# A change to a kernel

A Trainium2 kernel in Tile. Each change is traced through the code before it is run; then its result is given, and at the end why.

## The inputs

From the reference program:

~~~python
D_MODEL = 2048
BATCH = 1
SEQ = 1024
DEPTH = 1
DEC_BATCH = 8
DEC_SEQ = 8
PAST_LEN = 8192
PAGE_SIZE = 128
D_A = D_MODEL // 2
HEAD_A = 64
N_HEADS_A = D_A // HEAD_A
LORA_W = 64
LORA_A = 64
D_B = D_MODEL // 4
POOL_WINDOWS = (2, 4, 8, 16)
N_POOL = len(POOL_WINDOWS)
POOL_GC = D_B // N_POOL
POOL_BUF = max(POOL_WINDOWS) - 1
D_C = D_MODEL - D_A - D_B
N_GROUPS_C = 4
GC = D_C // N_GROUPS_C
CHUNK = 128
SHIFT_W = 3 * D_A + LORA_W + LORA_A
SPLIT_SIZES = (SHIFT_W, D_A, D_B, D_B, D_C, D_C, D_C)
SPLIT_IDX = tuple(int(i) for i in np.cumsum(SPLIT_SIZES)[:-1])
D_IN = sum(SPLIT_SIZES)
EPS = 1e-6
GN_EPS = HEAD_A * 1e-5
LN_EPS = 1e-5
kernel_name = "hybrid_rwkv7_pool_chunkgate_decode_step"
F32 = jnp.float32
_first_inputs = setup_inputs
_narrow_inputs = setup_inputs
~~~

The reference program's inputs, by name, type and shape:

~~~text
x_prompt: float32 [1, 1024, 2048]
x_sample: float32 [8, 8, 2048]
state_shift: float32 [1, 8, 3200]
state_wkv: float32 [1, 8, 16, 64, 64]
state_pool: float32 [1, 8, 15, 512]
norm_g: float32 [1, 2048]
final_norm_g: float32 [2048]
w_in: float32 [1, 2048, 6784]
shift_mu: float32 [1, 3200]
w0: float32 [1, 1024]
w_up: float32 [1, 64, 1024]
a0: float32 [1, 1024]
a_up: float32 [1, 64, 1024]
k_k: float32 [1, 1024]
k_a: float32 [1, 1024]
r_k: float32 [1, 16, 64]
lnx_g: float32 [1, 1024]
lnx_b: float32 [1, 1024]
pool_w: float32 [1, 4, 128, 128]
pool_scale: float32 [1, 512]
gmlp_ln_g: float32 [1, 512]
gmlp_ws: float32 [1, 4, 128, 128]
gmlp_b: float32 [1, 4, 128]
w_out: float32 [1, 2048, 2048]
~~~

## The kernel

This version passes the check below. Parts that the changes do not touch are left out, as marked.

~~~python
import math
from contextlib import ExitStack
import concourse.bass as bass
import concourse.tile as tile
from concourse import mybir
from concourse.masks import make_identity
from concourse._compat import with_exitstack
F32 = mybir.dt.float32
F32R = mybir.dt.float32r
BF16 = mybir.dt.bfloat16
AF = mybir.ActivationFunctionType
ALU = mybir.AluOpType
AX = mybir.AxisListType
PSUM = bass.MemoryType.PSUM
DRAM = bass.MemoryType.DRAM
P = 128
DM = 2048
NK = DM // P
SEQ = 1024
BLK = 512
UN = 256
ND = 64
NB = 8
TD = 8
DIN = 6784
SHW = 3200
CT_SH = SHW // P
HC = 0.5 * math.exp(-0.5)
EPS = 1e-6
GN_EPS = 64 * 1e-5
# ... lines 31 to 37 stand in the diff
    ap = ap.unsqueeze(axis)
    shape = list(ap.shape)
    shape[axis] = n
    return ap.broadcast_to(shape)
@with_exitstack
def tile_trunk(
    ctx: ExitStack,
    tc: tile.TileContext,
    x_prompt, x_sample, state_shift, state_wkv, state_pool, norm_g, final_norm_g, w_in,
    shift_mu, w0, w_up, a0, a_up, k_k, k_a, r_k, lnx_g, lnx_b, pool_w, pool_scale,
    gmlp_ln_g, gmlp_ws, gmlp_b, w_out,
    y_prompt, y_sample, p_shift, p_wkv, p_pool, s_shift, s_wkv, s_pool, s_chunk_v,
):
    nc = tc.nc
    sync, act_e, dve, pool_e, pe = nc.sync, nc.scalar, nc.vector, nc.gpsimd, nc.tensor
# ... lines 53 to 59 left out
    drb = ctx.enter_context(tc.tile_pool(name="drb", bufs=2, space=DRAM))
    catd = [drp.tile([NK, P, T], F32, name=f"cat{b}") for b, T in ((0, BLK + ND), (1, BLK))]
    xd = [drp.tile([5, 2, XS], F32, name=f"xd{i}") for i in range(2)]
# ... lines 63 to 67 left out
    maskD = ctile([P, 3, 64], "maskD")
# ... lines 69 to 80 left out
    stT = ctile([P, CT_SH, NB], "stT")
    sS = ctile([P, NB, CT_SH], "sS")
    poolT = ctile([P, 4, 120], "poolT")
    ucar = ctile([P, 4, 15], "ucar")
    sUp = ctile([P, 4, NB, 15], "sUp")
# ... lines 86 to 93 left out
    def norm_scale(pool, x, n):
# ... lines 95 to 100 left out
        pool_e.tensor_scalar(ss[:n], ss[:n], 1.0 / DM, EPS, op0=ALU.mult, op1=ALU.add)
        pool_e.tensor_tensor(ss[:n], ss[:n], neghalf[:n, 0:1], op=ALU.pow)
        return ss
    def norm_apply(x, n, ss, gb):
        dve.scalar_tensor_tensor(x[:n], x[:n], ss[:n], gb[:n], op0=ALU.mult, op1=ALU.mult)
# ... lines 106 to 119 left out
    wcount = [0]
    def wload(src):
        raw = wp.tile([P, BLK + ND], F32, tag="raw", name="raw", bufs=4)
        sync.dma_start(raw[:, :512].rearrange("p (k c) -> p k c", c=src.shape[2]), src)
        return raw
    def whigh(raw, keep=None):
        whi = keep[0] if keep else wp.tile([P, 512], F32R, tag="whi", name="whi", bufs=5)
        act_e.copy(whi, raw[:, :512])
        return whi
    def wlow(raw, whi, eng=None, keep=None):
        wlo = keep[1] if keep else wp.tile([P, 512], F32R, tag="wlo", name="wlo", bufs=5)
        wcount[0] += 1
        eng = eng or (pool_e if wcount[0] % 4 else dve)
        eng.tensor_sub(wlo, raw[:, :512], whi.bitcast(F32))
        return wlo
    def wsplit(src, keep=None):
        raw = wload(src)
        whi = whigh(raw, keep)
        return whi, wlow(raw, whi, None, keep)
    def w_src(i):
        ct, kh = ORDER[i // 4], i % 4
        return w_in[0, kh * 512:(kh + 1) * 512, ct * P:(ct + 1) * P].rearrange("(k p) c -> p k c", p=P)
    class Feed:
        def __init__(self):
            self.raws, self.his, self.parts, self.i = {}, {}, {}, 0
# ... lines 145 to 150 left out
                self.his[i] = whigh(self.raws[i])
        def low(self, i, eng=None):
            self.high(i)
            if i in self.raws and i not in self.parts:
                self.parts[i] = self.his[i], wlow(self.raws[i], self.his[i], eng)
        def piece(self):
            i = self.i
            for j in range(i, i + LS):
                self.low(j)
            self.i += 1
            return self.parts[i]
        def ahead(self, step):
            if step == 0:
                self.high(self.i - 1 + LS)
            elif step == 2:
# ... lines 166 to 172 stand in the diff
        xl = lo[k // 4][:, kk, t0:t1]
        wh = whi[:, kk * P:(kk + 1) * P]
# ... lines 175 to 181 stand in the diff
    def dense(b, ct, hi, lo, feed, part=None):
        assert ORDER[feed.i // 4] == ct
        spans = ((0, UN), (UN, BLK + ND)) if b == 0 else ((0, BLK),)
        ps = [part or psd_tile()] + [psd_tile() for _ in spans[1:]]
        todo = list(zip(spans, ps))[1 if part else 0:]
        steps = 0
        for kh in range(4):
# ... lines 189 to 199 stand in the diff
        return [ps[0][:, :UN], ps[0][:, UN:]]
    MU, W0, A0, KK, KA, RK, LG, LB, PS, GG = 0, 25, 33, 41, 49, 57, 65, 73, 81, 85
    HW0, HA0, HKA, OMHKA, HKK, NKK, HLG, HLB = range(8)
    hi, lo = h1 = act_tiles(0)
    with tc.tile_pool(name="prep", bufs=2) as pp, tc.tile_pool(name="setup", bufs=1) as sp, tc.manual_schedule():
        gb = pp.tile([P, DM], F32, name="gb", bufs=1)
        x5, n5, ss5 = [], [P] * 4 + [ND], []
        for tt, n in enumerate(n5):
            x = pp.tile([P, DM], F32, tag="x", name="x", bufs=5)
# ... lines 209 to 213 left out
            x5.append(x)
# ... lines 215 to 236 left out
        def scale(tt):
            ss5.append(norm_scale(pp, x5[tt], n5[tt]))
        def apply(tt, eng):
            x, n, ss = x5[tt], n5[tt], ss5[tt]
            w = DM if eng is dve else 1024
            dve.scalar_tensor_tensor(x[:n, :w], x[:n, :w], ss[:n], gb[:n, :w], op0=ALU.mult, op1=ALU.mult)
            if w < DM:
                pool_e.tensor_scalar(x[:n, w:], x[:n, w:], ss[:n], None, op0=ALU.mult)
                pool_e.tensor_tensor(x[:n, w:], x[:n, w:], gb[:n, w:], op=ALU.mult)
        def spread(tt, js=range(4)):
            t = slice(tt * P, tt * P + n5[tt])
            for j in js:
                pool, tag = ((pss, "s"), (psd, "d"))[(4 * tt + j) % 2]
                split_rows(x5[tt], n5[tt], pool, tag, j, hi[j][:, :, t], lo[j][:, :, t])
# ... lines 251 to 270 left out
        for k in range(0, 4):
            dense_k(part, hi, lo, k, feed.parts[0], 0, UN)
        for k in range(4, 8):
            dense_k(part, hi, lo, k, feed.parts[1], 0, UN)
        spread(4)
        for k in range(8, 12):
            dense_k(part, hi, lo, k, feed.parts[2], 0, UN)
        for k in range(12, 16):
            dense_k(part, hi, lo, k, feed.parts[3], 0, UN)
        both_halves(f_bm8, [8], bm8, "b")
        both_halves(f_maskA, [64], maskA, "a")
        for s in range(3):
            pool_e.tensor_tensor(
                maskD[:, s, :].rearrange("p (b t) -> p b t", b=8),
                maskP[:, s, :].rearrange("p (b t) -> p b t", b=8),
                bc(bm8, 2, 8), op=ALU.mult)
# ... lines 287 to 298 left out
        pool_e.iota(rcnt, pattern=[[0, 4], [1, 16]], base=1, channel_multiplier=0, allow_small_or_imprecise_dtypes=True)
# ... lines 300 to 339 left out
        for g in range(4):
            dve.tensor_tensor(
                wsD[:, g, :].rearrange("p (b t) -> p b t", b=8),
                bc(pt5[0:64, g * 8:(g + 1) * 8], 1, 8), bc(bm8[0:64], 2, 8), op=ALU.mult)
        def ts(out, in_, s1, s2, o0=ALU.mult, o1=ALU.add):
# ... lines 345 to 350 left out
        ts(der[:, HKK], pcol[:, KK:KK + 8], 0.5, 0.0)
        ts(der[:, NKK], pcol[:, KK:KK + 8], -1.0, 0.0)
# ... lines 353 to 357 left out
    def loader(src, T, hi, lo, pool=None):
        def load(k):
# ... lines 360 to 364 left out
            h_, l_ = hi[k // 4][:, k % 4, :T], lo[k // 4][:, k % 4, :T]
# ... lines 366 to 368 left out
    def gate(ps, n, sl):
        act_e.activation(sl[:, :n], ps[:, :n], AF.Tanh, scale=0.5)
        dve.scalar_tensor_tensor(sl[:, :n], sl[:, :n], 1.0, ps[:, :n], op0=ALU.add, op1=ALU.mult)
    def shift_evac(wk, b, ct, ps, xs, u):
# ... lines 373 to 375 left out
        st(xs[:, 1:UN], ps[u][:, 0:UN - 1], mu, xs[:, 1:UN], o1=ALU.add)
        before = ps[0][:, UN - 1:UN] if u else carry[:, ct:ct + 1]
        st(xs[:, 0:1], before, mu, xs[:, 0:1], o1=ALU.add)
        if n > UN:
            xd_ = xs[:, UN:].rearrange("p (b t) -> p b t", b=NB)
            pd = ps[1][:, UN:].rearrange("p (b t) -> p b t", b=NB)
            st(xd_[:, :, 1:8], pd[:, :, 0:7], mu, xd_[:, :, 1:8], o1=ALU.add)
            st(xd_[:, :, 0], stT[:, ct, :], mu, xd_[:, :, 0], o1=ALU.add)
# ... lines 384 to 386 left out
    def st(out, in0, s, in1, o0=ALU.mult, o1=ALU.mult, eng=None):
        (eng or dve).scalar_tensor_tensor(out, in0, s, in1, op0=o0, op1=o1)
    xcount = [0]
    def rwkv_unit(wk, b, p, u, lora, lw, got, pair_ops):
        dec = b == 0 and u == 1
        rs = [slice(0, 64), slice(64, P)]
        hs = [(0, rs[0], rs[1]), (1, rs[1], rs[0])]
        nch = 5 if dec else 4
        n = nch * 64
        col = lambda base: pcol[:, base + p:base + p + 1]
        dcol = lambda i: der[:, i, p:p + 1]
        c3 = lambda ap: ap[:, :n].rearrange("p (c t) -> p c t", t=64)
        (Q2, XB), lw = pair_ops[u], lw[u]
        xr, xk = got["xr", u], got["xk", u]
# ... lines 401 to 404 left out
        def pair(ap):
            return ap[:, :UN].rearrange("p (c t) -> p c t", t=64)
        def decv(ap):
            return ap[:, UN:UN + ND].rearrange("p (b t) -> p b t", t=8)
        def flat(ap):
            return ap.rearrange("p c t -> p (c t)")
        def ps_s(name):
            return pss.tile([P, 512], F32, tag="s", name=name)
        sq, sqh = tmp("sq"), tmpr("sqh")
        act_e.activation(sq[:, :n], xk[:, :n], AF.Square, scale=col(KK))
        act_e.activation(sqh[:, :n], xk[:, :n], AF.Square, scale=col(KK))
        zw, za = ps_s("zw"), ps_s("za")
        pe.matmul(zw[:, :n], lhsT=lora[0][:, 0, :], rhs=lw[0][:, :n], start=True, stop=False)
        pe.matmul(za[:, :n], lhsT=lora[0][:, 1, :], rhs=lw[1][:, :n], start=True, stop=False)
        pe.matmul(zw[:, :n], lhsT=lora[1][0:64, 0, :], rhs=lw[0][0:64, :n], start=False, stop=True)
        pe.matmul(za[:, :n], lhsT=lora[1][64:128, 1, :], rhs=lw[1][64:128, :n], start=False, stop=True)
        D = wk.tile([P, 4 * 65 + 72], F32, tag="D", name="D")
        Dp = D[:, :260].rearrange("p (c t) -> p c t", t=65)
        Dd = D[:, 260:].rearrange("p (b t) -> p b t", t=9)
# ... lines 424 to 451 stand in the diff
        pool_e.tensor_copy(DC, Dp[:, :, 64])
        if dec:
            DCd = wk.tile([P, NB], F32, tag="DCd", name="DCd", bufs=2)
            pool_e.tensor_copy(DCd, Dd[:, :, 8])
        def recip(c):
# ... lines 457 to 492 stand in the diff
                for h, r, _ in hs:
                    pe.matmul(gps[h][:, c % 4 * P:(c % 4 + 1) * P], lhsT=BE[r, c, h:h + 2, :].rearrange("p a s -> p (a s)"),
                              rhs=KG[r, c, h].rearrange("p a s -> p (a s)"), start=True, stop=True)
        def gview(gps, h, cv):
            w = cv.stop - cv.start
            return gps[h][:, :w * P].rearrange("p (w a t) -> p w a t", w=w, a=2)
        def gmask_n(gps, cv, m):
            for h, r, e in hs:
                dve.tensor_tensor(N[r, cv], gview(gps, h, cv)[r, :, h], bc(m[r, 0], 1, cv.stop - cv.start), op=ALU.mult)
        def gmask_q(gps, cv, m, h):
            r = rs[h]
            dve.tensor_tensor(Q2[r, cv, h, 1 - h], gview(gps, h, cv)[r, :, 1 - h], bc(m[r, 1], 1, cv.stop - cv.start), op=ALU.mult)
        def gmask_k(gps, cv, m, h):
# ... lines 506 to 545 stand in the diff
                m = nch - 2 if not odd else 2
# ... lines 547 to 582 stand in the diff
            tv = Tu[:U, :r * e].rearrange("p (a e) -> p a e", e=e)
            pool_e.tensor_tensor(tv, bc(Xu[:U, 0:r, r], 2, e), bc(Nu[:U, r, r + 1:16], 1, r), op=ALU.mult)
            pool_e.tensor_tensor(Xu[:U, 0:r, r + 1:16], Xu[:U, 0:r, r + 1:16], tv, op=ALU.add)
            if dec and r == 7:
                zp = ps_s("zp")
                for bb in range(NB):
                    pe.transpose(zp[:, bb * 64:(bb + 1) * 64], sti[:, bb].rearrange("p h j -> p (h j)"), ident[:64, :64])
                Zd = wk.tile([P, NB, 64], F32, tag="Zd", name="Zd", bufs=2)
            if dec and r == 9:
                act_e.copy(Zd.rearrange("p b i -> p (b i)"), zp)
            if dec and r == 13:
                t1 = ps_s("t1")
                for bb in range(NB):
# ... lines 596 to 617 stand in the diff
        dve.transpose(flat(XT), flat(X))
        def mm32(lhs, rhs, nm, o0=0, m=64, k0=0, k=64):
            q = ps_s(nm)
            qv = q[:, :nch * 32].rearrange("p (c t) -> p c t", t=32)
            for c in range(nch):
                for h in range(2):
                    r = slice(64 * h + k0, 64 * h + k0 + k)
                    pe.matmul(qv[64 * h + o0:64 * h + o0 + m, c], lhsT=lhs(r, c), rhs=rhs(r, c), start=True, stop=True)
            return qv
        def evens(t, r=slice(None), c=slice(None)):
# ... lines 628 to 654 stand in the diff
        for h, r, _ in hs:
# ... lines 656 to 662 stand in the diff
            cw = [cp[:, i * P:(i + 1) * P].rearrange("p (h i) -> p h i", h=2) for i in range(2)]
            cu = [cp[:, 256 + i * 64:320 + i * 64] for i in range(2)]
            for i, q in enumerate(cs):
                for h in range(2):
                    pe.matmul(cw[i][:, h], lhsT=KG[:, q, h].rearrange("p a t -> p (a t)"), rhs=SV[:, q, h, :], start=True, stop=True)
            Ws = []
            for i, q in enumerate(cs):
                W = wk.tile([P, 64], F32, tag="W", name="W", bufs=3)
                dve.tensor_copy(W[rs[0]], cw[i][rs[0], 0])
                act_e.copy(W[rs[1]], cw[i][rs[1], 1])
                Ws.append(W)
# ... lines 674 to 686 stand in the diff
                for h in range(2):
                    pe.matmul(cz[i][:, h], lhsT=Q2[:, q, h].rearrange("p a t -> p (a t)"), rhs=SV[:, q, h, :], start=True, stop=True)
            if c < 3:
                for h, r, _ in hs:
                    st(SV[r, c + 1, h, :], cz[0][r, h], DC[r, c:c + 1], ZD[r], o1=ALU.add)
                ZD = wk.tile([P, 64], F32, tag="ZD", name="ZD", bufs=2)
                for h, r, _ in hs:
                    act_e.activation(ZD[r], SV[r, c + 1, h, :], AF.Copy, scale=DC[r, c + 1:c + 2])
# ... lines 695 to 701 stand in the diff
        sm = wk.tile([P, 8], F32, tag="sm", name="sm")
        sv = wk.tile([P, 8], F32, tag="sv", name="sv")
        ysq = wk.tile([P, UN + ND], F32, tag="ysq", name="ysq")
        dve.reduce_sum(sm[:, :nch], c3(yc), axis=AX.X)
# ... lines 706 to 717 stand in the diff
        if dec:
# ... lines 719 to 729 stand in the diff
            pe.transpose(zo[:64, :P], Zc[:, p, :], ident)
            zs = wk.tile([64, 2, 64], F32, tag="T1", name="zs")
            act_e.copy(zs.rearrange("p h j -> p (h j)"), zo[:64, :P])
        if dec:
# ... lines 734 to 745 stand in the diff
            for h in range(2):
                sync.dma_start(s_wkv[0, :, 2 * p + h].rearrange("b i j -> i b j"), so[:, :, h, :])
        fp = ps_s("fp")
        for w in range(2):
# ... lines 750 to 756 stand in the diff
                m = nch - 2 if not odd else 2
# ... lines 758 to 770 stand in the diff
        n = UN + ND if dec else UN
        win = 2 << g
        U = wk.tile([P, NU_], F32, tag="xk", name="U", bufs=2)
        pool_e.tensor_copy(U[:, 0:15], ucar[:, g, :])
        act_e.copy(U[:, 15:15 + UN], ps[:, :UN])
        pool_e.tensor_copy(ucar[:, g, :], U[:, UN:UN + 15])
        Ud = U[:, 15 + UN:].rearrange("p (b r) -> p b r", r=23)
        if dec:
            pool_e.tensor_copy(Ud[:, :, 0:15], poolT[:, g, :].rearrange("p (b r) -> p b r", r=15))
            act_e.copy(Ud[:, :, 15:23], ps[:, UN:UN + ND].rearrange("p (b t) -> p b t", t=8))
            pool_e.tensor_copy(sUp[:, g], Ud[:, :, 8:23])
        m = NU_ if dec else 15 + UN
        cur, off, sh = U, 0, 1
        while sh < win:
            nxt = wk.tile([P, NU_], F32, tag="xr", name="sB", bufs=3)
# ... lines 786 to 789 left out
        lo = 0
        if b == 0 and u == 0:
            lo = min(win, 16)
            dve.tensor_tensor(cur[:, 15:15 + lo], cur[:, 15:15 + lo], rcnt[:, g, :lo], op=ALU.mult)
            dve.tensor_tensor(U[:, 15:15 + lo], cur[:, 15:15 + lo], U[:, 15:15 + lo], op=ALU.subtract)
        st(U[:, 15 + lo:15 + UN], cur[:, 15 + lo:15 + UN], 1.0 / win, U[:, 15 + lo:15 + UN], o1=ALU.subtract)
        if dec:
            cd = cur[:, 15 + UN:].rearrange("p (b r) -> p b r", r=23)
            st(Ud[:, :, 15:23], cd[:, :, 15:23], 1.0 / win, Ud[:, :, 15:23], o1=ALU.subtract)
        return [U[:, 15:15 + UN]] + ([Ud[:, :, 15:23]] if dec else []), n
    def in_block(wk, b, hi, lo, feed, part):
# ... lines 801 to 815 stand in the diff
            lraw = wk.tile([P, 2, P], F32, tag="ysq", name="lraw")
            for i, src in enumerate((w_up, a_up)):
                for r in (slice(0, 64), slice(64, P)):
                    sync.dma_start(lraw[r, i, :], src[0, :, p * P:(p + 1) * P])
            yield 6
            lora = [wk.tile([P, 2, P], F32R, tag=f"lora{i}", name=f"lora{i}") for i in range(2)]
            act_e.copy(lora[0], lraw)
            dve.tensor_sub(lora[1], lraw, lora[0].bitcast(F32))
            out += lora
            yield
        def evac(tag, ct, ps, got):
            for u in range(2):
                got[tag, u] = wk.tile([P, UN + ND], F32, tag=tag, name=tag, bufs=3 if tag == "xr" else 2)
                shift_evac(wk, b, ct, ps, got[tag, u], u)
                yield 1
        def evac_gate(ps, got):
            for u in range(2):
                got["sl", u] = wk.tile([P, UN + ND], F32, tag="sl", name="sl", bufs=4)
                gate(ps[u], width(u), got["sl", u])
                yield 1
        loras = [[] for _ in range(9)]
        lw, pair_ops = [], []
        def start(ps):
            for u in range(2):
                n = width(u)
                t = wk.tile([P, UN + ND], F32, tag="xr", name="xr", bufs=3)
                shift_evac(wk, b, 24, ps, t, u)
                yield 1
                act_e.activation(t[0:64, :n], t[0:64, :n], AF.Tanh)
                lt = [wk.tile([P, UN + ND], F32R, name=f"lw{i}{u}") for i in range(2)]
# ... lines 846 to 848 left out
                lw.append(lt)
                yield 1
            for u in range(2):
                nch = width(u) // 64
                Q2 = wk.tile([P, nch, 2, 2, 64], F32, name=f"Q2{u}")
                XB = wk.tile([P, nch, 2, 64], F32, name=f"XB{u}")
                pair_ops.append((Q2, XB))
                for h in range(2):
                    e = slice(64 - 64 * h, P - 64 * h)
                    pool_e.memset(Q2[e, :, h, 1 - h, :], 0.0)
                    pool_e.memset(XB[e, :, h, :], 0.0)
            yield
        ps = dense(b, 24, hi, lo, feed, part)
        later(start(ps), 0 if b == 0 else 8)
        later(lora_load(0, loras[0]), 12)
        tick()
        for p in range(8):
            got = {}
            for base, tag in ((0, "xr"), (8, "xk"), (16, "xv")):
                ps = dense(b, base + p, hi, lo, feed)
                ev = evac(tag, base + p, ps, got)
# ... lines 870 to 876 stand in the diff
            ps = dense(b, 25 + p, hi, lo, feed)
            ev = evac_gate(ps, got)
            later(ev, next(ev))
            tick()
        mixc = {}
        def poolw_load():
            mixc["w"] = wk.tile([P, 4, P], F32, tag="BE", name="poolw")
            sync.dma_start(mixc["w"], pool_w[0].rearrange("g c d -> c g d"))
            yield
        later(poolw_load(), 24)
        def pool_mix(g, u, pl, n, sl):
            mp = pss.tile([P, 512], F32, tag="s", name="mp")
            for v, o in zip(pl, (slice(0, UN), slice(UN, UN + ND))):
                pe.matmul(mp[:, o], lhsT=mixc["w"][:, g, :], rhs=v, start=True, stop=True)
            st(sl[:, :n], mp[:, :n], hps[:, g:g + 1], sl[:, :n])
# ... lines 892 to 894 left out
        def pool_group(g):
            ps = dense(b, 33 + g, hi, lo, feed)
            tick()
            pls = [pool_half(wk, b, g, u, ps[u]) for u in range(2)]
            ps = dense(b, 37 + g, hi, lo, feed)
            for u, (pl, n) in enumerate(pls):
                sl = wk.tile([P, UN + ND], F32, tag="xv", name="sl", bufs=2)
                gate(ps[u], n, sl)
                later(pool_mix(g, u, pl, n, sl), 16)
# ... lines 904 to 906 left out
        vn = [wk.tile([P, 2, 512], F32, tag=f"KG{u}", name=f"vn{u}") for u in range(2)]
# ... lines 908 to 919 left out
        for g in range(4):
            ps = dense(b, 45 + g, hi, lo, feed)
            vfs = []
            for u in range(2):
                vf = wk.tile([P, UN + ND], F32, tag="xk" if g % 2 else "xr", name="vf", bufs=2 if g % 2 else 3)
                act_e.copy(vf[:, :width(u)], ps[u][:, :width(u)])
                vfs.append(vf)
            later(v_rows(g, vfs), 16)
            tick()
        def v_norm():
            cst = wk.tile([P, 2, 512], F32, tag="sti", name="mixc")
# ... lines 931 to 934 left out
            if b == 0:
                vts.append((vd, 64))
# ... lines 937 to 945 left out
            for i, (v, n) in enumerate(vts):
                dve.tensor_scalar(v, v, mv[:n, i, 0:1], mv[:n, i, 1:2], op0=ALU.subtract, op1=ALU.mult)
            if b == 0:
                vo = wk.tile([64, 512], F32, tag="Zd", name="vo", bufs=2)
                pool_e.tensor_tensor(vo, vd, cst[:64, 1, :], op=ALU.mult)
                sync.dma_start(s_chunk_v[0].rearrange("b t c -> (b t) c"), vo)
            yield
        later(v_norm(), 16)
        pool_group(2)
        pool_group(3)
        def mix(g):
            ms = []
            for u in range(2):
# ... lines 959 to 965 left out
                st(m[:, :UN].rearrange("p (q t) -> p q t", q=2), mp[:, :UN].rearrange("p (q t) -> p q t", q=2), gg,
                   bc(mixc["b"][:, g, :], 1, 2), o1=ALU.add)
                if width(u) > UN:
                    st(m[:, UN:].rearrange("p (b t) -> p b t", t=8), mp[:, 256:320].rearrange("p (b t) -> p b t", t=8), gg,
                       bc(mixc["b"][:, g, 0:8], 1, 8), o1=ALU.add)
                ms.append(m)
            return ms
        for g in range(4):
            ms = mix(g)
            ps = dense(b, 41 + g, hi, lo, feed)
            for u, m in enumerate(ms):
                n = width(u)
                dve.tensor_tensor(m[:, :n], ps[u][:, :n], m[:, :n], op=ALU.mult)
            tick()
            ps = dense(b, 49 + g, hi, lo, feed)
            for u, m in enumerate(ms):
# ... lines 982 to 984 left out
                st(m[:, :n], m[:, :n], 0.5, sl[:, :n])
                cat_store(b, 12 + g, u, m[:, :n], n)
            tick()
        assert not pending
        if b == 0:
# ... lines 990 to 998 left out
            o = wk.tile([120, 512], F32, tag="sti", name="spo_s")
            act_e.copy(o, t[:120, :])
            sync.dma_start(s_pool[0].rearrange("b r c -> (b r) c"), o)
        else:
# ... lines 1003 to 1010 left out
            o = wk.tile([15, 512], F32, tag="sti", name="ppo_s")
            act_e.copy(o, t[:15, :])
            sync.dma_start(p_pool[0, 0], o)
    def out_block(b):
# ... lines 1015 to 1017 left out
        with tc.tile_pool(name=f"out{b}", bufs=1) as op:
            rows = []
            for tt in range(ntt):
                t0 = b * BLK + tt * P
                if tt < 4:
                    rows.append((x_prompt[0, t0:t0 + P], y_prompt[0, t0:t0 + P], slice(0, P)))
                else:
                    rows.append((xs_flat, ys_flat, slice(0, ND)))
# ... lines 1026 to 1034 left out
            if b == 0:
                dk = op.tile([P, NK, 2, ND], F32R, name="dk")
# ... lines 1037 to 1046 left out
            def side(g, k):
# ... lines 1048 to 1055 left out
                if b == 0 and g in (1, 2) and k % 8 == 0:
# ... lines 1057 to 1060 left out
                    side.x.append(x)
# ... lines 1062 to 1064 left out
            def next_rows(j):
                for i, s in enumerate("hl"):
                    nxt[i].append(act_tile(1, j, s))
# ... lines 1068 to 1074 left out
            def products(q, tt, k, whi, wlo):
                if tt == 4:
                    dd = dk[:, k].rearrange("p s t -> p (s t)")
                    pe.matmul(q, lhsT=dd, rhs=whi, start=(k == 0), stop=False)
                    pe.matmul(q, lhsT=dd, rhs=wlo, start=False, stop=(k == NK - 1))
                    return
                t0 = tt * P
                ah, al = chi[k // 4][:, k % 4, t0:t0 + P], clo[k // 4][:, k % 4, t0:t0 + P]
                pe.matmul(q, lhsT=ah, rhs=whi, start=(k == 0), stop=False)
                pe.matmul(q, lhsT=ah, rhs=wlo, start=False, stop=False)
                pe.matmul(q, lhsT=al, rhs=whi, start=False, stop=(k == NK - 1))
# ... lines 1086 to 1092 left out
            def group(g, tts):
                ps = out_tiles(tts)
                for k in range(NK):
# ... lines 1096 to 1106 left out
            def close(g, tts, ps, gain=True):
# ... lines 1108 to 1116 left out
                for tt in tts:
# ... lines 1118 to 1121 left out
                    if gain and (b == 1 or g == 3):
                        dve.tensor_tensor(rv, rv, fg[0][rr, gs], op=ALU.mult)
            def finish(tts, gain=False):
                for tt in tts:
                    _, dst, rr = rows[tt]
                    rs = op.tile([P, 1], F32, tag="rs", name="rs", bufs=2)
                    dve.reduce_sum(rs[rr], ss[rr, tt, :], axis=AX.X)
                    dve.tensor_scalar(rs[rr], rs[rr], 1.0 / DM, EPS, op0=ALU.mult, op1=ALU.add)
                    pool_e.tensor_tensor(rs[rr], rs[rr], neghalf[rr, 0:1], op=ALU.pow)
                    if gain:
                        for q in (2, 0, 3, 1):
                            cs = slice(q * 512, (q + 1) * 512)
                            rv = res[tt][rr, cs]
                            if q == 3:
                                st(rv, rv, rs[rr], fg[0][rr, cs])
                            elif q == 2:
                                dve.tensor_scalar(rv, rv, rs[rr], None, op0=ALU.mult)
                            else:
                                act_e.activation(rv, rv, AF.Copy, scale=rs[rr])
                            sync.dma_start(dst[:, cs], rv)
                        continue
                    for q in range(2):
                        cs = slice(q * 1024, (q + 1) * 1024)
                        if q:
                            act_e.activation(res[tt][rr, cs], res[tt][rr, cs], AF.Copy, scale=rs[rr])
                        else:
                            dve.tensor_scalar(res[tt][rr, cs], res[tt][rr, cs], rs[rr], None, op0=ALU.mult)
                        sync.dma_start(dst[:, cs], res[tt][rr, cs])
            def last_group():
                lags, lag = (0, 2, 5, 10), 10
                ps, kept = out_tiles(range(ntt)), []
                for k in range(NK + lag):
                    if k < NK:
                        kw = [op.tile([P, 512], F32R, tag=f"kw{i}", name="kw", bufs=lag + 2) for i in range(2)]
                        kept.append(wsplit(w_out_src(3, k), kw))
                    for tt in range(ntt):
                        if 0 <= k - lags[tt] < NK:
                            products(ps[tt], tt, k - lags[tt], *kept[k - lags[tt]])
                        if k - lags[tt] == NK - 1:
# ... lines 1161 to 1164 left out
            if b == 0:
                for g in range(3):
                    for tt in range(ntt):
                        rv = res[tt][rows[tt][2], g * 512:(g + 1) * 512]
                        dve.tensor_tensor(rv, rv, fg[0][rows[tt][2], g * 512:(g + 1) * 512], op=ALU.mult)
# ... lines 1170 to 1180 left out
    hi, lo = h1
    for b in range(2):
        with tc.tile_pool(name=f"work{b}", bufs=1) as wk:
            with tc.manual_schedule():
                in_block(wk, b, hi, lo, feed, part)
        (hi, lo), feed = out_block(b)
        part = None
_INS = ["x_prompt", "x_sample", "state_shift", "state_wkv", "state_pool", "norm_g", "final_norm_g", "w_in",
# ... lines 1189 to 1192 left out
def kernel(**inputs):
# ... lines 1194 to 1198 left out
    for name in _INS:
        a = np.ascontiguousarray(inputs[name])
        arrays[f"in_{name}_dram"] = a
        args.append(nc.dram_tensor(f"in_{name}_dram", a.shape, mybir.dt.from_np(a.dtype), kind="ExternalInput").ap())
    for i, shape in enumerate(_OUTS):
        args.append(nc.dram_tensor(f"out_{i}_dram", shape, F32, kind="ExternalOutput").ap())
# ... lines 1205 to 1208 left out
~~~

## The check

Each version is built for the chip and then run in the instruction-level simulator with its race detector on. The run must end, and the outputs must be finite and agree with the reference within bounds. A version can fail by a data race, a semaphore race, a deadlock, NaN or inf, wrong values, a read of memory that it has not written, or a refusal by the build. The simulator fills memory that was never written with NaN and refuses most reads of bytes that still belong to an earlier tile. Tile gives a tile its slot at its first write; tiles of one tag take their slots in the order in which the code first writes them, while other ready work may be reordered; a deadlock over slots is found when the kernel is built.

## Change 1, to the kernel above

~~~diff
--- before.py
+++ after.py
@@ -31,7 +31,8 @@
 LN_EPS = 1e-5
 XS = 4160
 LS, NPD, LD = 3, 3, 3
-GAP, CH, DT, DX, DP = 32, (2, 2, 1), 5, 4, 3
+GAP = 64
+Y = [[[2, 2, 2, 2, 2, 2, 2, 2, 2, 2, 2, 2, 2, 2, 2, 2, 2, 2, 2, 2, 2, 2, 2, 2, 2, 2, 2, 8, 6, 8, 4, 2, 4, 2, 2, 2, 2, 4, 2, 4, 4, 4, 3, 2, 2, 2, 6, 2, 4, 2, 2, 2, 4, 2] for _ in range(2)] for _ in range(2)]
 ORDER = [24] + [x + p for p in range(8) for x in (0, 8, 16, 25)] + [33, 37, 34, 38, 45, 46, 47, 48, 35, 39, 36, 40] \
     + [x + g for g in range(4) for x in (41, 49)]
 def bc(ap, axis, n):
@@ -166,7 +167,7 @@
                 self.low(self.i - 1 + LS)
                 self.load(self.i - 1 + LS + LD)
     hook = [None]
-    def dense_k(q, hi, lo, k, piece, t0, t1):
+    def dense_k(q, hi, lo, k, piece, t0, t1, pause=False):
         whi, wlo = piece
         kk = k % 4
         xh = hi[k // 4][:, kk, t0:t1]
@@ -175,7 +176,11 @@
         wl = wlo[:, kk * P:(kk + 1) * P]
         o = q[:, :t1 - t0]
         pe.matmul(o, lhsT=wh, rhs=xh, start=(k == 0), stop=False)
+        if pause and k % 2:
+            hook[0]()
         pe.matmul(o, lhsT=wh, rhs=xl, start=False, stop=False)
+        if pause and k % 2 == 0:
+            hook[0]()
         pe.matmul(o, lhsT=wl, rhs=xh, start=False, stop=(k == NK - 1))
     def psd_tile():
         return psd.tile([P, 512], F32, tag="d", name="dps")
@@ -189,11 +194,11 @@
             piece = feed.piece()
             for (t0, t1), q in todo:
                 for k in range(4 * kh, 4 * kh + 4):
-                    dense_k(q, hi, lo, k, piece, t0, t1)
+                    dense_k(q, hi, lo, k, piece, t0, t1, b == 1)
                     steps += 1
+                    if steps < NK * len(todo):
+                        hook[0]()
                     if steps % len(todo) == 0:
-                        if steps < NK * len(todo):
-                            hook[0]()
                         feed.ahead(steps // len(todo) % 4)
         if b == 0:
             return [ps[0][:, :UN], ps[1][:, :UN + ND]]
@@ -424,28 +429,28 @@
         pool_e.memset(Dp[:, :, 0], 1.0)
         if dec:
             pool_e.memset(Dd[:, :, 0], 1.0)
-        yield 1
+        yield Y[b][u][0]
         uu, tha = tmp("uu"), tmp("tha")
         act_e.activation(uu[:, :n], zw[:, :n], AF.Tanh, scale=0.5, bias=dcol(HW0))
         act_e.activation(tha[:, :n], za[:, :n], AF.Tanh, scale=0.5, bias=dcol(HA0))
         sql = tmpr("sql")
         dve.tensor_sub(sql[:, :n], sq[:, :n], sqh[:, :n].bitcast(F32))
-        yield 1
+        yield Y[b][u][1]
         act_e.activation(uu[:, :n], uu[:, :n], AF.Copy, bias=1.0)
-        yield 1
+        yield Y[b][u][2]
         S = tmp("S")
         dve.tensor_tensor_scan(S[:, :n], smask[:, :n], uu[:, :n], 0.0, op0=ALU.mult, op1=ALU.add)
         n2p = ps_s("n2p")
         pe.matmul(n2p[:, :n], lhsT=bones, rhs=sqh[:, :n], start=True, stop=False)
         pe.matmul(n2p[:, :n], lhsT=bones, rhs=sql[:, :n], start=False, stop=True)
-        yield 1
+        yield Y[b][u][3]
         Di = tmp("Di")
         act_e.activation(Di[:, :n], S[:, :n], AF.Exp, scale=HC)
         act_e.activation(Dp[:, :, 1:65], pair(S), AF.Exp, scale=-HC)
         if dec:
             act_e.activation(Dd[:, :, 1:9], decv(S), AF.Exp, scale=-HC)
         dve.tensor_scalar(sq[:, :n], n2p[:, :n], 2.0, 1e-12, op0=ALU.mult, op1=ALU.max)
-        yield 1
+        yield Y[b][u][4]
         kp = tmp("kp")
         act_e.activation(kp[:, :n], tha[:, :n], AF.Identity, scale=dcol(HKA), bias=dcol(OMHKA))
         DC = wk.tile([P, 4], F32, tag="DC", name="DC", bufs=3)
@@ -457,36 +462,35 @@
             cs = slice(c * 64, c * 64 + 64)
             dve.reciprocal(sq[:, cs], sq[:, cs])
         BE = wk.tile([P, nch, 3, 64], F32, tag="BE", name="BE")
-        yield 1
+        yield Y[b][u][5]
         dve.tensor_mul(kp[:, :n], kp[:, :n], xk[:, :n])
         recip(0)
-        yield 1
+        yield Y[b][u][6]
         dve.tensor_mul(BE[:, :, 1, :], c3(kp), c3(Di))
         recip(1)
-        yield 1
+        yield Y[b][u][7]
         st(Di[:, :n], tha[:, :n], 1.0, Di[:, :n], o0=ALU.add)
         recip(2)
-        yield 1
+        yield Y[b][u][8]
         st(kp[:, :n], xr[:, :n], col(RK), kp[:, :n])
         recip(3)
-        yield 1
+        yield Y[b][u][9]
         if dec:
             recip(4)
         dve.tensor_mul(Di[:, :n], Di[:, :n], sq[:, :n])
-        for h, r, _ in hs:
-            yield 1
-            st(BE[r, :, 2 * h, :], c3(xk)[r], dcol(HKK)[r], c3(Di)[r])
-        yield 1
+        yield Y[b][u][10]
         KG = wk.tile([P, nch, 2, 2, 64], F32, tag=f"KG{u}", name="KG")
         for h, r, _ in hs:
-            st(KG[r, 0:4, h, h, :], pair(xk)[r], dcol(NKK)[r], Dp[r, :, 0:64])
             pool_e.tensor_tensor(KG[r, 0:4, h, 1 - h, :], pair(xr)[r], Dp[r, :, 1:65], op=ALU.mult)
             if dec:
-                kd, rd = (KG[r, 4, h, x, :].rearrange("p (b t) -> p b t", t=8) for x in (h, 1 - h))
-                st(kd, decv(xk)[r], dcol(NKK)[r], Dd[r, :, 0:8])
-                pool_e.tensor_tensor(rd, decv(xr)[r], Dd[r, :, 1:9], op=ALU.mult)
-            yield 1
-        yield 1
+                pool_e.tensor_tensor(KG[r, 4, h, 1 - h, :].rearrange("p (b t) -> p b t", t=8), decv(xr)[r], Dd[r, :, 1:9], op=ALU.mult)
+            st(BE[r, :, 2 * h, :], c3(xk)[r], dcol(HKK)[r], c3(Di)[r])
+            yield Y[b][u][11]
+        for h, r, _ in hs:
+            st(KG[r, 0:4, h, h, :], pair(xk)[r], dcol(NKK)[r], Dp[r, :, 0:64])
+            if dec:
+                st(KG[r, 4, h, h, :].rearrange("p (b t) -> p b t", t=8), decv(xk)[r], dcol(NKK)[r], Dd[r, :, 0:8])
+            yield Y[b][u][12]
         N = wk.tile([P, nch, 64], F32, tag=f"N{u}", name="N")
         def gmm(gps, cs):
             for c in cs:
@@ -506,40 +510,49 @@
             e = rs[1 - h]
             dve.tensor_tensor(KG[e, cv, h].rearrange("p c a t -> p c (a t)"), gview(gps, h, cv)[e].rearrange("p w a t -> p w (a t)"),
                               bc(m[e, h:h + 2].rearrange("p a t -> p (a t)"), 1, cv.stop - cv.start), op=ALU.mult)
+        ndr = drb.tile([5, 2, XS], F32, tag="ndr", name="ndr")
+        U = nch * 8
         cP, cD = slice(0, 4), slice(4, 5)
+        if dec:
+            gps = [ps_s("gp") for _ in range(2)]
+            gmm(gps, (4,))
+            yield Y[b][u][13]
+            gmask_n(gps, cD, maskD)
+            for h in range(2):
+                gmask_k(gps, cD, maskD, h)
+                gmask_q(gps, cD, maskD, h)
+            yield Y[b][u][14]
         gps = [ps_s("gp") for _ in range(2)]
         gmm(gps, range(2))
         kph, kpl = tmpr("kph"), tmpr("kpl")
         act_e.copy(kph[:, :n], kp[:, :n])
-        yield 1
+        yield Y[b][u][15]
         gmm(gps, range(2, 4))
         pool_e.tensor_sub(kpl[:, :n], kp[:, :n], kph[:, :n].bitcast(F32))
-        yield 1
+        yield Y[b][u][16]
         gmask_n(gps, cP, maskP)
-        yield 1
+        yield Y[b][u][17]
+        for h in range(2):
+            sync.dma_start(ndr[:nch, h, :4096].rearrange("c (s t) -> s c t", t=64), N[rs[h]])
         for h in range(2):
             gmask_k(gps, cP, maskP, h)
             gmask_q(gps, cP, maskP, h)
-            yield 1
+            yield Y[b][u][18]
         xv = got["xv", u]
         vp = ps_s("vp")
-        if dec:
-            gpd = [ps_s("gp"), vp[:, 384:]]
-            gmm(gpd, (4,))
         for w in range(2):
             pe.transpose(vp[:, w * P:(w + 1) * P], xv[:, w * P:(w + 1) * P], ident)
         if dec:
             pe.transpose(vp[0:64, 256:384], xv[:, UN:UN + ND], ident)
-            yield 1
-            gmask_n(gpd, cD, maskD)
-        ndr = drb.tile([5, 2, XS], F32, tag="ndr", name="ndr")
-        U = nch * 8
-        yield 1
-        for h in range(2):
-            sync.dma_start(ndr[:nch, h, :4096].rearrange("c (s t) -> s c t", t=64), N[rs[h]])
+        yield Y[b][u][19]
         def units(d):
             v = d[:nch].rearrange("c h x -> (c h x)").rearrange("(u q) -> u q", q=1040)
             return v[:, :1024].rearrange("u (s t) -> u s t", t=64)[:, :, :16]
+        Nu = wk.tile([40, 16, 16], F32, tag="Nu", name="Nu")
+        Xu = wk.tile([40, 16, 16], F32, tag="Xu", name="Xu")
+        Tu = wk.tile([40, 64], F32, tag="Tu", name="Tu")
+        sync.dma_start(Nu[:U], units(ndr))
+        sync.dma_start(Xu[:U], units(ndr))
         SV = wk.tile([P, nch, 2, 64], F32, tag=f"SV{u}", name="SV")
         for odd in range(2):
             for h in range(2):
@@ -547,36 +560,27 @@
                 (act_e.copy if odd == h else dve.tensor_copy)(
                     SV[rs[1 - h], odd:nch:2, h, :],
                     vp[64 * odd:64 * odd + 64, :m * P].rearrange("p (w k i) -> p w k i", k=2, i=64)[:, :, h, :])
-        yield 1
+        yield Y[b][u][20]
         bps = [ps_s("bp") for _ in range(2)]
         for c in range(nch):
             for h, r, _ in hs:
                 pe.transpose(bps[h][:, c * 64:(c + 1) * 64], BE[r, c, h:h + 2, :].rearrange("p a s -> p (a s)"), ident[r, r])
-        yield 1
+        yield Y[b][u][21]
         for h in range(2):
-            if dec:
-                gmask_k(gpd, cD, maskD, h)
-                gmask_q(gpd, cD, maskD, h)
             act_e.copy(Q2[:, :nch, h, h, :], c3(bps[h]))
             if not h:
-                yield 1
+                yield Y[b][u][22]
+        if dec:
+            sti = wk.tile([64, NB, 2, 64], F32, tag="sti", name="sti")
+            for h in range(2):
+                sync.dma_start(sti[:, :, h, :], state_wkv[0, :, 2 * p + h].rearrange("b i j -> i b j"))
         bo = ps_s("bo")
         pe.matmul(bo[:, :n], lhsT=bones, rhs=kph[:, :n], start=True, stop=False)
         pe.matmul(bo[:, :n], lhsT=bones, rhs=kpl[:, :n], start=False, stop=True)
-        yield 1
-        Nu = wk.tile([40, 16, 16], F32, tag="Nu", name="Nu")
-        Xu = wk.tile([40, 16, 16], F32, tag="Xu", name="Xu")
-        Tu = wk.tile([40, 64], F32, tag="Tu", name="Tu")
-        sync.dma_start(Nu[:U], units(ndr))
-        sync.dma_start(Xu[:U], units(ndr))
+        yield Y[b][u][23]
         bv = wk.tile([P, UN + ND], F32, tag="bv", name="bv", bufs=3)
         dve.tensor_mul(bv[:, :n], bo[:, :n], xv[:, :n])
-        yield 1
-        if dec:
-            sti = wk.tile([64, NB, 2, 64], F32, tag="sti", name="sti")
-            for h in range(2):
-                sync.dma_start(sti[:, :, h, :], state_wkv[0, :, 2 * p + h].rearrange("b i j -> i b j"))
-        yield 1
+        yield Y[b][u][24]
         pool_e.memset(Xu[:U].rearrange("u s t -> u (s t)")[:, ::17], 1.0)
         for r in range(1, 15):
             e = 15 - r
@@ -596,22 +600,22 @@
                     for h, r_, _ in hs:
                         pe.matmul(t1[r_, bb * 16:(bb + 1) * 16], lhsT=Zd[r_, bb, :], rhs=KG[r_, 4, h, :, bb * 8:(bb + 1) * 8], start=True, stop=True)
             if r % 2 == 0:
-                yield 1
-        yield 1
+                yield Y[b][u][25]
+        yield Y[b][u][26]
         if dec:
             for h, r, _ in hs:
                 dve.tensor_copy(KG[r, 4, h].rearrange("p a (b t) -> p a b t", t=8),
                                 t1[r, :128].rearrange("p (b a t) -> p a b t", a=2, t=8))
                 pool_e.tensor_copy(SV[r, 4, h, :], ident[r, r])
-        yield DT - 1
+        yield Y[b][u][27]
         xdr = xd[xcount[0] % 2]
         xcount[0] += 1
         sync.dma_start(units(xdr), Xu[:U])
-        yield 3
+        yield Y[b][u][28]
         X = wk.tile([P, nch, 64], F32, tag="X", name="X")
         for h in range(2):
             sync.dma_start(X[rs[h]], xdr[:nch, h, :4096].rearrange("c (s t) -> s c t", t=64))
-        yield DX
+        yield Y[b][u][29]
         XT = wk.tile([P, nch, 64], F32, tag="XT", name="XT")
         Q16 = wk.tile([P, nch, 32], F32, tag="Q16", name="Q16")
         Q32 = wk.tile([P, nch, 32], F32, tag="Q32", name="Q32")
@@ -628,27 +632,27 @@
             return t.rearrange("p c (q z e) -> p c q z e", z=2, e=16)[r, c][..., 0, :]
         def qe(ap):
             return ap.rearrange("p c (q e) -> p c q e", e=16)
-        yield 2
+        yield Y[b][u][30]
         q = mm32(lambda r, c: N[r, c, :], lambda r, c: evens(XT, r, c), "qa")
-        yield 1
+        yield Y[b][u][31]
         mA = maskA.rearrange("p (q z e) -> p q z e", z=2, e=16)[:, :, 0, :]
         dve.tensor_tensor(qe(Q16), qe(q), bc(mA, 1, nch), op=ALU.mult)
-        yield 2
+        yield Y[b][u][32]
         d2 = mm32(lambda r, c: X[r, c, :], lambda r, c: Q16[r, c, :], "d2")
-        yield 1
+        yield Y[b][u][33]
         dve.tensor_tensor(evens(XT), qe(d2), evens(XT), op=ALU.add)
-        yield 1
+        yield Y[b][u][34]
         dve.transpose(flat(X), flat(XT))
-        yield 1
+        yield Y[b][u][35]
         q = mm32(lambda r, c: N[r, c, 32:64], lambda r, c: XT[r, c, 0:32], "qb", 32, 32, 0, 32)
-        yield 1
+        yield Y[b][u][36]
         for r in (slice(32, 64), slice(96, 128)):
             act_e.copy(Q32[r], q[r])
         for h, eng in enumerate((act_e.copy, pool_e.tensor_copy)):
             eng(XB[rs[h], :nch, h, :], X[rs[h]])
-        yield 2
+        yield Y[b][u][37]
         d3 = mm32(lambda r, c: Q32[r, c, :], lambda r, c: X[r, c, 32:64], "d3", 0, 32, 32, 32)
-        yield 1
+        yield Y[b][u][38]
         dve.tensor_copy(XB[0:32, :nch, 0, 32:64], d3[0:32])
         act_e.copy(XB[64:96, :nch, 1, 32:64], d3[64:96])
         yc = wk.tile([P, UN + ND], F32, tag="yc", name="yc")
@@ -656,7 +660,7 @@
             act_e.copy(SV[r, 0, h, :], Zc[r, p, :])
         ZD = wk.tile([P, 64], F32, tag="ZD", name="ZD", bufs=2)
         act_e.activation(ZD, Zc[:, p, :], AF.Copy, scale=DC[:, 0:1])
-        yield 2
+        yield Y[b][u][39]
         for c in range(4):
             cs = [0, 4] if dec and c == 0 else [c]
             cp = psc.tile([P, 512], F32, tag="c", name="cp")
@@ -674,13 +678,13 @@
             for i, q in enumerate(cs):
                 for h, _, e in hs:
                     act_e.copy(yc[e, q * 64:(q + 1) * 64], cw[i][e, h])
-            yield CH[0]
+            yield Y[b][u][40]
             for i, q in enumerate(cs):
                 pe.matmul(cu[i], lhsT=XB[:, q].rearrange("p a t -> p (a t)"), rhs=Ws[i], start=True, stop=True)
             for i, q in enumerate(cs):
                 dve.tensor_copy(SV[rs[0], q, 0, :], cu[i][rs[0]])
                 act_e.copy(SV[rs[1], q, 1, :], cu[i][rs[1]])
-            yield CH[1]
+            yield Y[b][u][41]
             cq = ps_s("cq")
             cz = [cq[:, i * P:(i + 1) * P].rearrange("p (h i) -> p h i", h=2) for i in range(2)]
             for i, q in enumerate(cs):
@@ -695,7 +699,7 @@
             else:
                 for h, r, _ in hs:
                     st(Zc[r, p, :], cz[0][r, h], DC[r, 3:4], ZD[r], o1=ALU.add)
-            yield CH[2]
+            yield Y[b][u][42]
             for i, q in enumerate(cs):
                 for h, _, e in hs:
                     dve.tensor_tensor(yc[e, q * 64:(q + 1) * 64], yc[e, q * 64:(q + 1) * 64], cz[i][e, h], op=ALU.add)
@@ -706,12 +710,12 @@
         dve.tensor_scalar(sm[:, :nch], sm[:, :nch], 1.0 / 64, None, op0=ALU.mult)
         dve.tensor_tensor(c3(yc), c3(yc), bc(sm[:, :nch], 2, 64), op=ALU.subtract)
         act_e.activation(ysq[:, :n], yc[:, :n], AF.Square)
-        yield 1
+        yield Y[b][u][43]
         if dec:
             svx = wk.tile([P, 2, NB, 64], F32, tag="sti", name="svx")
             for h in range(2):
                 pool_e.tensor_tensor(svx[:, h], bc(SV[:, 4, h, :], 1, NB), bc(bm8, 2, 64), op=ALU.mult)
-        yield 1
+        yield Y[b][u][44]
         dve.reduce_sum(sv[:, :nch], c3(ysq), axis=AX.X)
         dve.tensor_scalar(sv[:, :nch], sv[:, :nch], 1.0 / 64, GN_EPS, op0=ALU.mult, op1=ALU.add)
         pool_e.tensor_tensor(sv[:, :nch], sv[:, :nch], neghalf[:, :nch], op=ALU.pow)
@@ -719,11 +723,11 @@
             zq = ps_s("zq")
             for h in range(2):
                 pe.matmul(zq[rs[h], :], lhsT=Q2[:, 4, h, h, :], rhs=svx[:, h].rearrange("p b i -> p (b i)"), start=True, stop=True)
-        yield 1
+        yield Y[b][u][45]
         if dec:
             dve.tensor_tensor(Zd.rearrange("p b i -> p (b i)"), zq, Zd.rearrange("p b i -> p (b i)"), op=ALU.add)
             pool_e.tensor_tensor(Zd, Zd, bc(DCd, 2, 64), op=ALU.mult)
-        yield DP
+        yield Y[b][u][46]
         dve.tensor_tensor(c3(yc), c3(yc), bc(sv[:, :nch], 2, 64), op=ALU.mult)
         if b == 1 and u == 1:
             zo = ps_s("zo1")
@@ -734,12 +738,12 @@
             so = wk.tile([64, NB, 2, 64], F32, tag="sti", name="so")
             for b0 in (0, 4):
                 if b0:
-                    yield 1
+                    yield Y[b][u][47]
                 zo = ps_s("zo")
                 for bb in range(4):
                     pe.transpose(zo[:64, bb * P:(bb + 1) * P], Zd[:, b0 + bb, :], ident)
                 act_e.copy(so[:, b0:b0 + 4].rearrange("p b h j -> p (b h j)"), zo[:64, :])
-        yield 2
+        yield Y[b][u][48]
         if b == 1 and u == 1:
             sync.dma_start(p_wkv[0, 0, 2 * p:2 * p + 2].rearrange("h i j -> i h j"), zs)
         if dec:
@@ -750,7 +754,7 @@
             pe.transpose(fp[:, w * P:(w + 1) * P], yc[:, w * P:(w + 1) * P], ident)
         if dec:
             pe.transpose(fp[0:64, 256:384], yc[:, UN:UN + ND], ident)
-        yield 1
+        yield Y[b][u][49]
         yf = wk.tile([P, UN + ND], F32, tag="ysq", name="yf")
         for odd in range(2):
             for h in range(2):
@@ -758,13 +762,13 @@
                 act_e.activation(c3(yf)[rs[h], odd:nch:2],
                                  fp[64 * odd:64 * odd + 64, :m * P].rearrange("p (w k t) -> p w k t", k=2, t=64)[:, :, 1 - h, :],
                                  AF.Identity, scale=dcol(HLG)[rs[h]], bias=dcol(HLB)[rs[h]])
-        yield 1
+        yield Y[b][u][50]
         dve.tensor_tensor(bv[:, :n], yf[:, :n], bv[:, :n], op=ALU.add)
-        yield 1
+        yield Y[b][u][51]
         pool_e.tensor_tensor(bv[:, :n], bv[:, :n], got["sl", u][:, :n], op=ALU.mult)
-        yield 2
+        yield Y[b][u][52]
         cat_store(b, p, u, bv[:, :n], n)
-        yield 1
+        yield Y[b][u][53]
     NU_ = 15 + UN + NB * 23
     def pool_half(wk, b, g, u, ps):
         dec = b == 0 and u == 1
@@ -801,15 +805,15 @@
         width = lambda u: UN + ND if b == 0 and u == 1 else UN
         pending = []
         slot, seq = [0], [0]
-        def later(gen, d):
+        def later(gen, d, f=2):
             seq[0] += 1
-            pending.append((slot[0] + d, seq[0], gen))
+            pending.append((slot[0] + f * d, seq[0], gen, f))
         def tick():
             for item in sorted(x for x in pending if x[0] <= slot[0]):
                 pending.remove(item)
                 d = next(item[2], None)
                 if d:
-                    pending.append((item[0] + d, item[1], item[2]))
+                    pending.append((item[0] + item[3] * d, item[1], item[2], item[3]))
             slot[0] += 1
         hook[0] = tick
         def lora_load(p, out):
@@ -870,7 +874,7 @@
                 later(ev, next(ev))
                 if tag == "xk":
                     for u in range(2):
-                        later(rwkv_unit(wk, b, p, u, loras[p], lw, got, pair_ops), 2 + GAP * u)
+                        later(rwkv_unit(wk, b, p, u, loras[p], lw, got, pair_ops), 4 + GAP * u, 1)
                     if p < 7:
                         later(lora_load(p + 1, loras[p + 1]), 37)
                 tick()
~~~

### Trace

1. Hunks in order.
- `GAP, CH, DT, DX, DP` go; `GAP = 64` and a table `Y[b][u][i]` come in.
- `dense_k` gains `pause`; with it, `hook[0]()` is called between matmuls of one accumulation.
- `dense` calls the hook once per `dense_k` instead of once per k.
- `rwkv_unit` yields take `Y` values. `KG`/`BE` writes are reordered (tags `KG{u}`, `BE`). The decode chunk's `gps` and masks move ahead of the prompt chunks. `ndr`, `Nu` and `Xu` loads move earlier, and the `sti` load moves earlier (tag `sti`).
- `later`/`tick` carry a factor `f`; units use start `4 + GAP * u` and factor 1.

2. Table length. The highest index used is 53, so 54 entries are needed. By role, entry 27 must be the 8 (formerly `DT - 1`), preceded by 27 twos. The 8 is followed by 26 entries, so the last index is 53. The 6 at 46 matches the old `DP` of 3 and the 3 at 42 falls on the former `CH[2]`. No entry is zero, so `if d:` never drops a unit early.

3. Ticks per dense. For b = 0, `todo` has two spans: 32 steps, 31 hooks, then `tick()`: 32. For b = 1: 15 hooks after steps, 16 from `pause`, one `tick()`: 32. Before it was 16, so time doubles evenly, and `f=2` doubles the other delays. The first dense with `part` gives 15 hooks, but `later(start(ps), ...)` comes after it, so nothing is pending there. Paused hooks put other matmuls between those of an open group, but `psd` and `pss` tiles are separate banks, so no `start` reaches another group's bits. That closes.

4. Spacing of units. Each p has four denses, 128 ticks. Units start at S+4 and S+68, so `u=1` of p+1 starts 128 ticks after `u=1` of p. For b = 0 the `u=1` unit is the decode one.

5. Time line of the decode unit, starting at 0. Entries 0 to 9 reach 20; `Y[10]` 22, where `KG` is first written; two of `Y[11]` 26; two of `Y[12]` 30; `gmm(gps, (4,))` at 30, its masks at 32, `gmm(gps, range(2))` at 34. Then 36, 38 `gmask_n`, 40 and 42 the other masks, 44 `vp`, 46 `Nu`/`Xu`/`SV`, 48 `bp`, 50 first `Q2` copy, 52 second copy and the `sti` DMAs. Memset of `Xu` at 56; seven `Y[25]` reach 70; then 72, 80 `xdr`, 86 `X`, 94 `XT`, 122 chain start. Each c takes 4+4+3 = 11, so the chain ends at 166. `svx` 168, `zq` 170, 172, first half of `so` 178, second half 180, `Y[48]` = 4 gives 184: the `s_wkv` DMA and `fp`. The prompt-only unit lacks entries 13, 14 and 47.

6. New operands. Does the early decode `gmm` read complete `KG`? Rows for chunk 4 are written by `pool_e.tensor_tensor(KG[r, 4, h, 1 - h, :]...` and `st(KG[r, 4, h, h, :]...` at 22 to 28, before 30. `BE` is complete by 24. `gview` with `w=1` reads columns 0 to 127, which c = 4 writes at `c % 4 = 0`. The Pool operands are `KG`, `xr` and `D`, all SBUF. `N` chunk 4 is written at 32 and chunks 0 to 3 at 38, before `ndr` at 40. These close.

7. `Q2` is one untagged tile reused by every p, so program order decides its data. Does the next p overwrite it too early? The new `gmask_q` for chunk 4 comes at 128+32 = 160, into `[h, 1 - h]`; chunk 4 was last read whole at c = 0, tick 130. `zq` at 170 reads only `Q2[:, 4, h, h, :]`, rewritten at 178. Prompt masks come at 168, after the last chain read at 163. `SV{u}` is rewritten at 174, after `svx` reads it at 168. No wrong data here.

8. `KG1`: the next p writes at 150, while c = 3 of the old unit reads at 155. Is that a cycle? The waiting write is on Pool, with DVE `KG` writes following at 154. The old read on PE needs the `SV` writes of c = 2, issued on DVE at 152, ahead of those DVE waits. Weight pieces are prepared several pieces ahead. The wait can be met, so this only stalls.

9. `yc`, one buffer: the next unit (`u=0`, prompt) first writes at 64+118 = 182, on ACT; the old decode unit's `fp` transposes read at 184, on PE. The transposes need `yc` finished on DVE at 178, and the new unit's dependent `cu` matmuls come only at 186. Again a stall across two engines, not a cycle.

10. Tag `sti`, one buffer (`wk` has `bufs=1`, and none is given). In each decode unit it holds `sti`, then `svx`, then `so`. `so` is written on ACT at 178 and 180; its last reader is
`sync.dma_start(s_wkv[0, :, 2 * p + h]..., so[:, :, h, :])` at 184. The next p's first write is
`sync.dma_start(sti[:, :, h, :], state_wkv...)` at 128+52 = 180. So the load that needs the slot comes four ticks before the store that frees it.

11. Is this like steps 8 and 9? There the freeing reader sits on another queue. Here both are issued from `sync`. If the queue keeps written order, the load of p = 1 waits for the release of `so` of p = 0, and that release needs two stores behind the load on the same queue. Nothing can move the load: `svx` and `so` of p = 0 take the slot first.

12. Was it so before? Old decode times in the same unit: `sti` at 56, so 184 for the next p; the store also at 184. On a tie, `sorted` takes the smaller `seq`, the older unit, so the stores were emitted first. The old code met this bound exactly; moving `sti` up by 4 ticks breaks it, while the store stays at 184.

13. Could the scheduler take the ready store ahead of the blocked load? `in_block` runs under `tc.manual_schedule()`, whose body is not printed. Other ready work may be reordered, which would rescue the build; a schedule kept by hand points to written order. This is the remaining doubt.

14. Remaining tags. `Xu` lives from 46 to 80, and the next first write is at 64+42 = 106. `X`, `XT` and `BE` live well under 64 ticks. `bv` (3 buffers) lives 140 ticks against 192. `lraw` on tag `ysq` takes S+74 to S+86, clear of `ysq` and `yf`. These close.

15. Weighing: the data order holds wherever it was followed, and two cross-engine waits resolve. The `sti` slot is the fault met first, between p = 0 and p = 1 of block 0: a DMA load waits on a store queued behind it on `sync`. The forecast is a deadlock over a slot, found at build, unless the scheduler pulls the stores ahead.

Verdict before the run: it deadlocks (chance of passing: 22 in 100).

### Result

The version deadlocked.

~~~text
DeadlockException: Deadlock detected!
Tile sti_2940 (needed by I-2941, InstDMACopy from kernel.py::576) is waiting for a slot of tag 'sti' (without tag= or offset=, a tile's tag is its name) of pool 'work0' (bufs=1); all of that tag's slots are held by so_2912.
If the tiles on a line above must be live at the same time, raise bufs= for their tag or give some of them another tag.
  line 1209, in kernel: with tile.TileContext(nc) as tc:
~~~

## Trying a fix

Steps 10 to 12 found it: I-2941 is the next pair's `sti` load, four ticks ahead of the `s_wkv` stores that release `so_2912`, on the same queue. A repair must place the load no earlier than the stores: after `Y[24]` it ties at 184, where `sorted` emits the older unit first.

~~~diff
--- before.py
+++ after.py
@@ -571,8 +571,4 @@
             if not h:
                 yield Y[b][u][22]
-        if dec:
-            sti = wk.tile([64, NB, 2, 64], F32, tag="sti", name="sti")
-            for h in range(2):
-                sync.dma_start(sti[:, :, h, :], state_wkv[0, :, 2 * p + h].rearrange("b i j -> i b j"))
         bo = ps_s("bo")
         pe.matmul(bo[:, :n], lhsT=bones, rhs=kph[:, :n], start=True, stop=False)
@@ -582,4 +578,8 @@
         dve.tensor_mul(bv[:, :n], bo[:, :n], xv[:, :n])
         yield Y[b][u][24]
+        if dec:
+            sti = wk.tile([64, NB, 2, 64], F32, tag="sti", name="sti")
+            for h in range(2):
+                sync.dma_start(sti[:, :, h, :], state_wkv[0, :, 2 * p + h].rearrange("b i j -> i b j"))
         pool_e.memset(Xu[:U].rearrange("u s t -> u (s t)")[:, ::17], 1.0)
         for r in range(1, 15):
~~~

The load moves from tick 52 to 56 of its unit, hence to 184 of the older one, behind its stores. Its reader, the `zp` transposes at `r == 7`, comes at 62, still later. The table and all yields stay as they are. The tie leaves no spare tick. The remaining risk is a second slot wait that the build had not yet reached, on `KG0`, `KG1`, `yc` or tag `BE` under `poolw`; recounted, each is freed from another queue. Chance of passing: 82 in 100.

The patched version passed the check.

The run confirms that the patch cures the fault for the check (it was not run on a chip): the load now follows the stores, on a tie. It gives up the change's earlier `sti` load; everything else stays, the `KG1`, `yc` and `BE` waits included. "A repair must place the load no earlier than the stores" is too strong: a second buffer for the tag, or a tag of its own for the load's tile, both of the kind that the message offers, would let the load stay ahead of the stores, if SBUF has room.

## Why change 1 failed

A slot passes on only after its tile's last reader, as the message's holder shows, and under `tc.manual_schedule()`, on one queue, that reader must be emitted before the DMA that takes the slot; `Y` and `tick` set that order. Before the change, in doubled ticks, the stores came at 182 and the next load at 184. The change moved the load 4 earlier and the stores 2 later: the chain's third yield adds 4, less 2 saved before it.

On a chip. The build stops while the instructions are being ordered, so no program exists and nothing reaches a chip.

The trace in hindsight. The forecast was right. Step 10 decided it: load at 180, stores at 184, and step 11 put both on `sync`; both recount exactly.

Step 12 has the next load right at 184, but "the store also at 184" and "The old code met this bound exactly" are false. Old stores fall at slot 91, or 182 doubled, against a load at 184: no tie, and `seq` order was not needed. "while the store stays at 184" is false too; it moved from 182. Only in the patched version do load and stores tie at 184.

Step 13's doubt over `tc.manual_schedule()` rested on an unprinted body; the deadlock settles that the stores were not pulled ahead. Step 8's weight pieces stand in the code: `piece` keeps `LS` of them ready, three with the current one. The overlaps of step 8 (`KG1` written at 150, read at 155) and step 9 (`yc` written at 182, read at 184) remain in the patched version, which passes.

To carry over. When a change retimes interleaved generators that share the slots of a tag, recount the tick of each tile's first write against the tick of the last reader of the tile whose slot it takes. Under `tc.manual_schedule()`, a first write that is emitted earlier only stalls where that reader can still run; it deadlocks where the reader is queued behind it, as with two DMAs issued on one queue.
